# A change to a kernel

A Trainium2 kernel in raw Bass. Each change is traced through the code before it is run; then its result is given, and at the end why.

## The inputs

From the reference program:

~~~python
D_MODEL = 1024
BATCH = 1
SEQ = 256
DEPTH = 1
N_HEADS = 8
HEAD_DIM = 128
ATTN_WIDTH = N_HEADS * HEAD_DIM
ROPE_THETA = 10000.0
IDX_HEADS = 8
IDX_DIM = 64
IDX_TOPK_MAX = 256
Q_BLOCK = 32
SGU_GROUPS = 8
SGU_WIDTH = 1024
SGU_GROUP_DIM = SGU_WIDTH // SGU_GROUPS
CHUNK = 128
N_GROUPS = 4
EXPERTS_PER_GROUP = 8
N_EXPERTS = N_GROUPS * EXPERTS_PER_GROUP
TOP_K_INNER = 2
D_EXPERT = 256
NORM_EPS = 1e-6
SPLIT_SIZES = (ATTN_WIDTH, ATTN_WIDTH, ATTN_WIDTH,
               IDX_HEADS * IDX_DIM, IDX_DIM, IDX_HEADS,
               SGU_WIDTH, SGU_WIDTH,
               D_MODEL, D_MODEL)
D_IN_PROJ = sum(SPLIT_SIZES)
HEAD_DIM_2 = 64
A_HEADS = 4
B_HEADS = 4
C_HEADS = 8
C_KV_HEADS = 2
A_W = A_HEADS * HEAD_DIM_2
B_W = B_HEADS * HEAD_DIM_2
C_QW = C_HEADS * HEAD_DIM_2
C_KVW = C_KV_HEADS * HEAD_DIM_2
N_BRANCH = 3
IN_SIZES = (A_W, A_W, A_W, B_W, B_W, B_W, B_HEADS, C_QW, C_KVW, C_KVW, D_MODEL, D_MODEL, D_MODEL)
IN_COLS = sum(IN_SIZES)
MOBA_BLOCK = 256
def setup_inputs(seed=0):
    out = dict(first_inputs(seed))
    for name, value in second_inputs(seed + 1).items():
        if name != "x":
            out[name + "_2"] = value
    return out
def setup_inputs(seed=0):
    import zlib
    import numpy as np
    out = dict(_drawn_inputs(seed))
    spreads = {}
    factors = {'sgu_norm_g': 2.796,
     'b_router_group': 4.862,
     'b_router_expert': 3.831,
     'ln1_2': 2.712,
     'sinks_2': 5.041,
     'conv_b_2': 3.824,
     'ln2_2': 3.273}
    for name, (base, spread) in spreads.items():
        noise = np.random.default_rng([zlib.crc32(name.encode()), seed]).standard_normal(out[name].shape)
        drawn = base * np.exp(spread * noise) if base else spread * noise
        out[name] = __import__('jax').numpy.asarray(drawn.astype(out[name].dtype))
    for name, factor in factors.items():
        out[name] = (out[name] * factor).astype(out[name].dtype)
    return out
~~~

## The kernel

This version passes the check below. Parts that the changes do not touch are left out, as marked.

~~~python
import numpy as np
import concourse.bass as bass
from concourse import mybir
from contextlib import ExitStack
P = 128
S = 256
NT = S // P
D = 1024
KT = D // P
HEADS = 8
IDX_HEADS = 8
IDX_DIM = 64
# ... lines 13 to 17 left out
BANK = 512
UNIT = 512
# ... lines 20 to 27 left out
FFN_TILES = 22
FFN_UNITS = FFN_TILES // 2
# ... lines 30 to 32 left out
EPS = 1e-6
# ... lines 34 to 215 left out
        after = next(n for n, s in enumerate(steps) if (s.get("kind"), s.get("i")) == behind)
# ... lines 217 to 246 left out
def two_blocks(nc, a, out):
# ... lines 248 to 253 left out
    with ctx:
        def sb(name, shape, dt=fp32):
            return ctx.enter_context(nc.sbuf_tensor(name, shape, dt))
        def sem(name):
            return ctx.enter_context(nc.semaphore(name))
# ... lines 259 to 272 left out
        down_odd_a = at_kib("down_odd_a", 176, [P, 2, 2, D])
        down_odd_b = at_kib("down_odd_b", 104, [P, 2, 2, D])
        h_tok = at_kib("h_tok", 96, [P, NT, D])
# ... lines 276 to 283 left out
        v_tok = at_kib("v_tok", 136, [P, NT, D])
        su = at_kib("su", 144, [P, KT, S])
        su_tok = su[:, :, :].rearrange("p f t -> p (f t)").rearrange("p (t d) -> p t d", t=NT)
        wide_g2 = su[:, 0:4, :].rearrange("p f t -> p (f t)")
        ys_lo = at_kib("ys_lo", 144, [P, KT, S], r32)
        sv = at_kib("sv", 152, [P, NT * D])
        sv_tok = sv[:, :].rearrange("p (t d) -> p t d", t=NT)
        gate_sv = sv[:, :].rearrange("p (f t) -> p f t", t=S)
        down_hi = at_kib("down_hi", 152, [P, 2 * D], r32)
        gate_ga = at_kib("gate_ga", 160, [P, KT, S])
        ga_tok = gate_ga[:, :, :].rearrange("p f t -> p (f t)").rearrange("p (t d) -> p t d", t=NT)
        sgu_bias = gate_ga[:, 4:8, :].rearrange("p f t -> p (f t)")
# ... lines 296 to 301 stand in the diff
        choice_a, choice_b = at_kib("choice_a", 134, [P, BANK]), at_kib("choice_b", 200, [P, BANK])
        up_more = [at_kib("up_more_a", 96, [P, KT // 2, UNIT]), at_kib("up_more_b", 192, [P, KT // 2, UNIT])]
        mreg = at_kib("mreg", 168, [P, NT * D])
        xs_tok = mreg[:, :].rearrange("p (t d) -> p t d", t=NT)
        junk = mreg[:, :].rearrange("p (t d) -> p t d", t=NT)
        merged = mreg[:, :].rearrange("p (f t) -> p f t", t=S)
        rope_a = mreg[:, 0:2 * BANK].rearrange("p (b n) -> p b n", b=2)
        rope_b = mreg[:, 2 * BANK:4 * BANK].rearrange("p (b n) -> p b n", b=2)
# ... lines 310 to 314 left out
        sgu_raw = oreg[:, 0:D].rearrange("p (g s) -> p g s", g=8)
        sgu_wt = oreg[:, D:2 * D].rearrange("p (g t) -> p g t", g=8)
# ... lines 317 to 332 left out
        forget = [v_tok[:, 0, 640:D], v_tok[:, 1, 640:D], qk[:, 13 * S:13 * S + 384], qk[:, 13 * S + 384:16 * S]]
# ... lines 334 to 353 left out
        ss, ms, rstd, nwt, half_neg, ss_g, rstd2, scale_q = [cell(NT) for _ in range(8)]
        freq, sinks, b_f = cell(2), cell(8), cell(4)
        nmax, sums, rinv, esink = cell(4), cell(4), cell(4), cell(4)
        m8, top2, ss_half, gain2, half_ms = cell(16), cell(16), cell(4), cell(KT), cell(NT)
# ... lines 358 to 376 left out
        xg = [qk[:, c:c + D].rearrange("p (k c) -> p k c", k=KT) for c in (768, 2560)]
        silu_g, act_tok = qk[:, 1792:2048], qk[:, 2048:2304]
        act_feat = qk[:, 2304:2560].rearrange("p (f c) -> p f c", f=2)
        y_slots = [qk[:, c:c + D] for c in (768, 2560)]
        x_feat = [qk[:, c:c + D].rearrange("p (k t) -> p k t", k=KT) for c in (2560, 768)]
# ... lines 382 to 384 left out
        ps = ctx.enter_context(nc.psum_tensor("ps", [P, 8, BANK], fp32))
# ... lines 386 to 400 left out
        bias_out, bias_in, normf_in, lnf_in, out_done = sem("bias_out"), sem("bias_in"), sem("normf_in"), sem("lnf_in"), sem("out_done")
# ... lines 402 to 408 left out
        squares, pow_ready, xs_ready, norm_tr = sem("squares"), sem("pow_ready"), sem("xs_ready"), sem("norm_tr")
# ... lines 410 to 428 left out
        down_a, down_b, y_a, y_b, scattered = sem("down_a"), sem("down_b"), sem("y_a"), sem("y_b"), sem("scattered")
        scaled, squares_g, ms_ready, rstd_ready = sem("scaled"), sem("squares_g"), sem("ms_ready"), sem("rstd_ready")
        logf_ready, exp_f, ln_f, forget_ready, cum_ready = sem("logf_ready"), sem("exp_f"), sem("ln_f"), sem("forget_ready"), sem("cum_ready")
        esink_ready = sem("esink_ready")
        ff_up_in, ff_down_in = [sem(f"ff_up_in{n}") for n in range(2)], [sem(f"ff_down_in{n}") for n in range(2)]
# ... lines 434 to 440 stand in the diff
            def __init__(self, eng, done):
                self.eng, self.done, self.n = eng, done, 0
            def step(self, ins):
                self.n += 1
                ins.then_inc(self.done, 1)
                self.eng.wait_ge(self.done, self.n)
# ... lines 447 to 461 left out
        def wait_split(eng, n, half=1):
# ... lines 463 to 468 left out
        def col(tensor, base, u):
            if isinstance(u, int):
# ... lines 471 to 486 left out
        def staged3(n, cols=UNIT):
            return staged(n)[:, 0:KT * cols].rearrange("p (k c) -> p k c", c=cols)
        def parts(pair, cols=UNIT):
            return [w[:, 0:KT * UNIT // cols * cols].rearrange("p (k c) -> p k c", c=cols) for w in pair]
        def ff_stage(p):
            return stage_b[:, :] if p == 0 else stage2[:, 0, :]
        def ff_down_pair(u):
            if not isinstance(u, int) or u < FFN_UNITS - 2:
                return down_hi[:, :], down_lo[:, :]
            if u == FFN_UNITS - 2:
                return down_hi9[:, :], down_lo9[:, :]
            return tuple(x[:, 0:2 * D] for x in ff_pair(0))
        def ff_down_stage(p):
            return stage2[:, 1, 2 * D * p:2 * D * (p + 1)]
# ... lines 501 to 518 left out
        down_last = [x.rearrange("p k c -> p (k c)").rearrange("p (f c) -> p f c", c=D) for x in up_odd_home]
        def expert_up(p, half, j, last=False):
# ... lines 521 to 531 left out
        def expert_down(p, j, last=False):
# ... lines 533 to 541 left out
        def _(eng):
# ... lines 543 to 593 left out
            for t in range(NT):
                eng.dma_start(h_tok[:, t, :], x_view[:, t, :]).then_inc(x_in[t], 16)
# ... lines 596 to 602 left out
            def small_loads():
                for s in range(2):
                    eng.dma_start(gain2[:, 4 * s:4 * s + 4], a["norm2_g"][0, s * BANK:(s + 1) * BANK].rearrange("(p k) -> p k", k=4)).then_inc(gain2_in, 16)
# ... lines 606 to 609 left out
                eng.dma_start(sgu_bias, a["sgu_b"][0].rearrange("g t -> (g t)").unsqueeze(0).broadcast_to([P, D])).then_inc(misc_in, 16)
# ... lines 611 to 638 left out
            def load_rest(it0):
# ... lines 640 to 660 left out
                for half in range(2):
                    for j in range(QUAD):
                        cols = slice(half * BANK, (half + 1) * BANK)
                        e = QUADS * QUAD - QUAD + j
                        eng.dma_start(expert_down(1, j, True)[:, :, cols], w_down[:, e, :, cols]).then_inc(down_last_in[half], 16)
# ... lines 666 to 737 left out
            def load_ff(u, p):
                static = isinstance(u, int)
                if not static or u >= 2:
                    eng.wait_ge(ff_lo, u * 2 - 2)
                cols = slice(u * 256, u * 256 + 256) if static else bass.ds(u * 256, 256)
                for b in range(2):
                    dst = ff_stage(p).rearrange("p (k b c) -> p k b c", k=KT, b=2)[:, :, b, :]
                    eng.dma_start(dst, w_up2[b][:, :, cols]).then_inc(ff_up_in[p], 16)
                if not static or u >= 2:
                    eng.wait_ge(ffd_lo, u - 1)
                rows = slice(2 * u, 2 * u + 2) if static else bass.ds(u * 2, 2)
# ... lines 749 to 754 left out
            load_ff(1, 1)
            eng.wait_ge(h_ready, 8)
            eng.dma_start(wide_g2, a["ln_f_2"].unsqueeze(0).broadcast_to([P, D])).then_inc(lnf_in, 16)
            with eng.Fori(1, FFN_UNITS // 2) as i:
                load_ff(i * 2, 0)
# ... lines 760 to 767 stand in the diff
            eng.wait_ge(consts_ready, 3)
            def three(out, still, moving, first, last):
                mm(out, still[0], moving[0], start=first, stop=False)
                mm(out, still[0], moving[1], start=False, stop=False)
# ... lines 772 to 789 left out
            def fill_pj(s):
# ... lines 791 to 811 left out
                if s["unit"] is not None:
                    w = parts(split_pair(s["unit"]), {"pab": D, "pc": D}.get(kind, WIDTH.get(kind, UNIT)))
# ... lines 814 to 819 left out
                elif kind in ("v", "sv", "g2"):
                    last = by_tokens(bank, 0, BANK, i % 2, w, 0)
# ... lines 822 to 833 left out
                elif (kind, i) == ("wo2", 0):
                    by_tokens(bank, 0, BANK, 0, w, 0, ks=range(0, 6))
# ... lines 836 to 838 left out
                    last = by_tokens(bank, 0, BANK, 0, w, 0, ks=range(6, KT))
                elif kind in ("wo", "wo2"):
                    last = by_tokens(bank, 0, BANK, i % 2, w, 0)
# ... lines 842 to 1060 left out
            def norm(i):
                halves = [range(0, KT // 2), range(KT // 2, KT)] if i == 2 else [range(KT)]
                for t, ks in [(t, ks) for ks in halves for t in range(NT)]:
                    if i == 2:
                        eng.wait_ge(scaled, 2 * (ks.start // (KT // 2)) + t + 1)
# ... lines 1066 to 1092 left out
            def quad(r, q, p, tail=False):
# ... lines 1094 to 1137 left out
                def down(half):
                    for f in range(2):
                        for j in range(QUAD):
                            last = mm(ps[CAP * j:CAP * (j + 1), half, :], act_feat[:, f, CAP * j:CAP * (j + 1)],
                                      expert_down(p, j, final)[:, f, half * BANK:(half + 1) * BANK], start=(f == 0), stop=(f == 1),
                                      skip_group_check=True)
                    last.then_inc((down_a, down_b)[half], 1)
                def scatter(t, half):
                    return mm(ps[:, 4 + 2 * t + half, :], spread[:, t * P:(t + 1) * P],
                              y_slots[p][:, half * BANK:(half + 1) * BANK], start=False, stop=False,
# ... lines 1148 to 1183 left out
            def ffn():
                for primed in (ff_conv, ff_down):
                    eng.sem_inc(primed, 1)
                def up(u, p):
                    eng.wait_ge(ff_lo, u * 2 + 2)
                    if not isinstance(u, int) or u >= 2:
                        eng.wait_ge(ff_conv, u)
                    w = parts(ff_pair(1 - p))
# ... lines 1192 to 1194 left out
                def down(u, p):
# ... lines 1196 to 1198 left out
                    order = [(m, t, hf) for m in range(2) for t in range(NT) for hf in range(2)]
                    if isinstance(u, int) and u == FFN_UNITS - 1:
                        order = [(m, t, hf) for t in range(NT) for hf in range(2) for m in range(2)]
                    for m, t, hf in order:
                        still = [x[:, p, m, t * P:(t + 1) * P] for x in (act_hi, act_lo)]
                        c = m * D + hf * BANK
                        moving = [x[:, c:c + BANK] for x in pair]
# ... lines 1206 to 1214 stand in the diff
                    down(i * 2, 0)
                    up(i * 2 + 2, 0)
                    down(i * 2 + 1, 1)
                up(FFN_UNITS - 2, 1)
                up(FFN_UNITS - 1, 0)
                down(FFN_UNITS - 3, 0)
                down(FFN_UNITS - 2, 1)
                down(FFN_UNITS - 1, 0)
# ... lines 1223 to 1238 left out
        def _(eng):
# ... lines 1240 to 1243 left out
            def squares_of(i, t):
# ... lines 1245 to 1248 left out
                act(xs_tok[:, t, :], h_tok[:, t, :], ACT.Square, accum_out=ss[:, t:t + 1]).then_inc(squares, 1)
            def between(t):
                eng.wait_ge(scaled, 3 + t)
                act(junk[:, t, :], ps[:, 4 + 2 * t:6 + 2 * t, :].rearrange("p b n -> p (b n)"), ACT.Square,
                    accum_out=ss[:, t:t + 1]).then_inc(squares, 1)
                eng.wait_ge(squares, 3 + t)
                act(junk[:, t, :], h_tok[:, t, :], ACT.Square, accum_out=ss_g[:, t:t + 1]).then_inc(squares_g, 1)
            def norm(i):
# ... lines 1257 to 1264 left out
                for b in range(4):
                    eng.wait_ge(norm_tr, 4 * (0, None, 1, 2)[i] + b + 1)
                    for m in range(2):
                        k = 2 * b + m
                        act((raw_hi if i == 2 else x_hi)[:, k, :], ps[:, norm_bank(i, b), m * S:(m + 1) * S], ACT.Copy,
                            scale=vec[:, g0 + k:g0 + k + 1]).then_inc(xf_act, 1)
            def split(n, half):
# ... lines 1272 to 1276 left out
                cols = slice(half * u["size"] // 2, (half + 1) * u["size"] // 2)
                act(split_pair(n)[0][:, cols], staged(n)[:, cols], ACT.Copy).then_inc(hi_ready, 1)
            def split_first(half):
                eng.wait_ge(first_in[half], 16 * 3)
                size = units[units_one]["size"]
                cols = slice(half * size // 2, (half + 1) * size // 2)
                act(split_pair(units_one)[0][:, cols], staged(units_one)[:, cols], ACT.Copy).then_inc(first_hi, 1)
            def split_tiles(hi, src, f):
                act(hi[:, f:f + 2, :], src[:, f:f + 2, :], ACT.Copy).then_inc(act_split, 1)
            def evac_pj(s):
# ... lines 1287 to 1292 left out
                if kind == "v":
                    act(v_tok[:, i % 2, (i // 2) * BANK:(i // 2 + 1) * BANK], src, ACT.Copy).then_inc(free, 1)
                elif kind == "sv":
                    act(sv_tok[:, i % 2, (i // 2) * BANK:(i // 2 + 1) * BANK], src, ACT.Gelu_apprx_tanh).then_inc(free, 1)
                elif kind == "su":
                    act(su[:, 2 * i:2 * i + 2, :], two, ACT.Gelu_apprx_tanh).then_inc(free, 1)
                elif kind == "ga":
                    if i == 2:
                        eng.wait_ge(mixed, 4)
                    act(gate_ga[:, 2 * i:2 * i + 2, :], two, ACT.Tanh, scale=0.5).then_inc(free, 1)
                elif kind == "gb":
                    if i == 0:
                        eng.wait_ge(at_full, where["mix", 3] + 1)
                    act(gate_sv[:, 2 * i:2 * i + 2, :], two, ACT.Tanh, scale=0.5).then_inc(free, 1)
                elif kind == "g2":
                    dst = (su_tok, sv_tok, ga_tok)[i // 4]
                    c = (i % 4) // 2 * BANK
                    act(dst[:, i % 2, c:c + BANK], src, ACT.Tanh, scale=0.5).then_inc(free, 1)
# ... lines 1311 to 1313 left out
                elif kind == "qka" and i == 0:
                    act(qk2_feat[:, 0:2, :], two, ACT.Copy).then_inc(free, 1)
                elif kind == "kbvb":
                    if i == 1:
                        act(v_tok[:, :, 384:640], two, ACT.Copy).then_inc(free, 1)
                    else:
                        act(qk2_feat[:, 6:8, :], two, ACT.Copy).then_inc(free, 1)
                elif kind == "qbkc":
                    f, tiles = ((4, 2), (12, 1))[i]
                    act(qk2_feat[:, f:f + tiles, :], two[:, 0:tiles, :], ACT.Copy).then_inc(free, 1)
                elif kind == "qc":
                    act(qk2_feat[:, 8 + 2 * i:10 + 2 * i, :], two, ACT.Copy).then_inc(free, 1)
            def evac_at(s):
# ... lines 1327 to 1329 left out
                if kind == "xt":
                    half_square(i % 2, i // 2)
                    eng.wait_ge(at_full, n + 1)
                    act(x_feat[i % 2][:, 4 * (i // 2):4 * (i // 2) + 4, :], src.rearrange("p (k t) -> p k t", k=4), ACT.Copy).then_inc(free, 1)
# ... lines 1334 to 1338 left out
                elif kind == "xn":
                    eng.wait_ge(at_full, n + 1)
                    for m in range(2):
                        k = 2 * i + m
                        act(x_hi[:, k, :], src[:, m * S:(m + 1) * S], ACT.Copy, scale=vec[:, C_LN1 + k:C_LN1 + k + 1]).then_inc(xn_hi, 1)
                elif kind == "rrow":
                    eng.wait_ge(at_full, n + 1)
                    act(r_row[:, :], src[:, 0:S], ACT.Copy).then_inc(free, 1)
                elif kind == "sguw":
                    eng.wait_ge(at_full, n + 1)
                    act(sgu_wt[:, 4 * i:4 * i + 4, :], src.rearrange("p (g t) -> p g t", g=4), ACT.Copy).then_inc(free, 1)
                elif kind == "qk":
# ... lines 1351 to 1353 left out
                    act(lp[:, i % 2, P:384], lp[:, i % 2, P:384], ACT.Exp, bias=nmax[:, c + 1:c + 2],
                        accum_out=sums[:, c + 1:c + 2]).then_inc(exp_done, 1)
# ... lines 1356 to 1359 left out
                elif kind == "mt":
                    eng.wait_ge(at_full, n + 1)
                    t, u = i // 2, i % 2
                    act(x_hi[:, 4 * u:4 * u + 4, t * P:(t + 1) * P], src.rearrange("p (k c) -> p k c", k=4), ACT.Copy).then_inc(mt_hi, 1)
                elif kind == "pt":
# ... lines 1365 to 1367 left out
                    act(ptb[:, i % 2, :], src[:, 0:384], ACT.Copy).then_inc(free, 1)
                elif kind == "av":
                    eng.wait_ge(at_full, n + 1)
                    if i < HEADS:
                        act(ya_hi[:, i, :], src[:, 0:S], ACT.Copy).then_inc(av_hi, 1)
                    else:
                        act(o2_hi[:, out2(i - HEADS)[1], :], src[:, 0:S], ACT.Copy).then_inc(av_hi, 1)
# ... lines 1375 to 1382 left out
            def half_square(t, s):
# ... lines 1384 to 1386 left out
                act(square_junk, h_tok[:, t, s * BANK:(s + 1) * BANK], ACT.Square, scale=D ** -0.5,
                    accum_out=ss_half[:, 2 * t + s:2 * t + s + 1]).then_inc(half_squares, 1)
            def route():
                for t in range(NT):
# ... lines 1391 to 1393 left out
                    for s in range(2):
                        last = act(by_tile(xs_tok, t, s), interleaved(h_tok, t, s), ACT.Copy, scale=rstd[:, t:t + 1])
                    last.then_inc(routed_xs, 1)
                eng.wait_ge(gates_in, 1)
                for t in range(NT):
                    act(weight[:, t, :], inside[:, t, :], ACT.Exp, bias=neg_v[:, t:t + 1]).then_inc(gates_exp, 1)
                    act(g_cell[1][:, t, :], lg[:, t, 0:GROUPS], ACT.Exp, bias=neg_g[:, t:t + 1],
                        accum_out=gsum[:, t:t + 1]).then_inc(gates_exp, 1)
            def moe():
                def quads(r):
                    with eng.Fori(0, QUADS // 2) as i:
                        for p in range(2):
# ... lines 1406 to 1408 left out
                            act(spread, ps[:, 3, 0:S], ACT.Copy).then_inc(spread_ready, 1)
# ... lines 1410 to 1412 left out
                            act(act_feat, ps[:, 3, S:2 * S].rearrange("p (f c) -> p f c", f=2), ACT.Copy).then_inc(actf_ready, 1)
                            eng.wait_ge(down_a, it + 1)
                            act(y_slots[p][:, 0:BANK], ps[:, 0, :], ACT.Copy).then_inc(y_a, 1)
# ... lines 1416 to 1421 left out
                eng.dma_start(wide_g[:, :], a["norm_f_g"].unsqueeze(0).broadcast_to([P, D])).then_inc(normf_in, 16)
            def log_sigmoid():
                eng.wait_ge(exp_f, 1)
                act(lf2, logf, ACT.Exp, scale=-1.0).then_inc(exp_f, 1)
                eng.wait_ge(exp_f, 3)
                act(lf2, lf2, ACT.Ln).then_inc(ln_f, 1)
            def ff_split_up(u, p):
                eng.wait_ge(ff_up_in[p], (u - p) * 16 + 32)
                if not isinstance(u, int) or u >= 2:
# ... lines 1431 to 1433 left out
                for half in range(2):
                    cols = slice(half * KT * UNIT // 2, (half + 1) * KT * UNIT // 2)
                    act(ff_pair(1 - p)[0][:, cols], ff_stage(p)[:, cols], ACT.Copy).then_inc(ff_hi, 1)
            def ffn():
                def split_down(u, p):
                    eng.wait_ge(ff_down_in[p], (u - p) * 8 + 16)
                    if not isinstance(u, int) or u < FFN_UNITS - 2:
                        eng.wait_ge(ff_down, u + 1)
                    elif u == FFN_UNITS - 1:
                        eng.wait_ge(ff_up, u)
                    act(ff_down_pair(u)[0], ff_down_stage(p), ACT.Copy).then_inc(ffd_hi, 1)
                def unit(u, p):
                    if isinstance(u, int) and u == FFN_UNITS - 3:
                        ff_split_up(u + 2, p)
                    eng.wait_ge(ff_up, u + 1)
                    for m in range(4):
                        at = (m // 2) * FFN_TILES + m % 2
                        last = act(conv[:, p, m, :], ps[:, 2 * p + m // 2, (m % 2) * S:(m % 2 + 1) * S], ACT.Identity,
                                   bias=col(vec, C_CONVB + at, u), scale=col(vec, C_TAP2 + at, u))
                    last.then_inc(ff_tap, 1)
                    if not isinstance(u, int) or u != FFN_UNITS - 1:
# ... lines 1455 to 1458 left out
                    if isinstance(u, int) and u == FFN_UNITS - 1:
                        eng.wait_ge(ff_down, u)
                    act(act_hi[:, p, :, :].rearrange("p m t -> p (m t)"), silu_ff[:, p, :], ACT.Copy).then_inc(ff_act_hi, 1)
                    if not isinstance(u, int):
                        ff_split_up(u + 2, p)
                    elif u == FFN_UNITS - 2:
                        split_down(u + 1, 1 - p)
                ff_split_up(1, 1)
                with eng.Fori(0, (FFN_UNITS - 3) // 2) as i:
                    unit(i * 2, 0)
                    unit(i * 2 + 1, 1)
# ... lines 1470 to 1479 stand in the diff
                        split(s["unit"], s["half"])
                    elif s["unit"] == units_one and s["half"] == 0:
                        split_first(0)
                elif s["op"] == "ffsplit":
                    if s["half"] == 0:
# ... lines 1485 to 1504 left out
                elif s["op"] == "ffn":
                    ffn()
                elif s["op"] == "between":
                    between(1)
# ... lines 1509 to 1519 stand in the diff
            chain = Chain(eng, dve_done)
            step = chain.step
            def newton(y, m, tmp):
                step(tt(tmp, y, y, ALU.mult))
                step(tt(tmp, tmp, m, ALU.mult))
                step(ts(tmp, tmp, -0.5, 1.5, ALU.mult, ALU.add))
                step(tt(y, y, tmp, ALU.mult))
            def norm_tile(i, t):
                eng.wait_ge(pow_ready, (0, None, None, 4)[i] + t + 1)
                one = slice(t, t + 1)
                newton(rstd[:, one], ms[:, one], nwt[:, one])
                ts(xs_tok[:, t, :], h_tok[:, t, :], rstd[:, one], None, ALU.mult).then_inc(xs_ready, 1)
# ... lines 1532 to 1548 left out
            def split(n, half):
                u = units[n]
                cols = slice(half * u["size"] // 2, (half + 1) * u["size"] // 2)
# ... lines 1552 to 1556 left out
                tt(lo[:, cols], staged(n)[:, cols], hi[:, cols].bitcast(fp32), ALU.subtract).then_inc(lo_ready, 1)
            splits = [0]
            def split_tiles(lo, src, hi, f):
                splits[0] += 1
                eng.wait_ge(act_split, splits[0])
                tt(lo[:, f:f + 2, :], src[:, f:f + 2, :], hi[:, f:f + 2, :].bitcast(fp32), ALU.subtract).then_inc(dve_split, 1)
            def ff_split_up(u, p, halves=range(2)):
                for half in halves:
                    eng.wait_ge(ff_hi, u * 2 + half + 1)
                    cols = slice(half * KT * UNIT // 2, (half + 1) * KT * UNIT // 2)
                    hi, lo = ff_pair(1 - p)
                    tt(lo[:, cols], ff_stage(p)[:, cols], hi[:, cols].bitcast(fp32), ALU.subtract).then_inc(ff_lo, 1)
            def angles():
# ... lines 1570 to 1575 left out
                for c in (c1, c2, c3):
                    step(stt(flat(ang), flat(turns), -c, flat(ang), ALU.mult, ALU.add))
                step(ts(ang, ang, -3.1415925, 3.1415925, ALU.max, ALU.min))
                eng.sem_inc(ang_ready, 1)
                step(stt(flat(turns), flat(ang), -1.0, flat(ang), ALU.mult, ALU.max))
                step(ts(turns, turns, -1.0, float(np.pi / 2), ALU.mult, ALU.add))
# ... lines 1582 to 1590 left out
            def rope(n, tiles, idx):
# ... lines 1592 to 1598 left out
                tt(ra, src, cos_t[:, k:k + 1, :].broadcast_to([P, tiles, S]), ALU.mult)
                w = 32 if idx else 64
                for q in range(0, P, w):
                    o = q + w if (q // w) % 2 == 0 else q - w
                    last = tt(rb[o:o + w], src[q:q + w], sin_t[q:q + w, k:k + 1, :].broadcast_to([w, tiles, S]), ALU.mult)
# ... lines 1604 to 1607 left out
            def rope_key(n):
                eng.wait_ge(trig_ready, 2)
                for to in (0, IDX_DIM):
                    tt(rope_a[to:to + 64, 0, 0:S], ps[0:64, n % 4, 0:S], cos_t[0:64, 1, :], ALU.mult)
                    tt(rope_b[to + 32:to + 64, 0, 0:S], ps[0:32, n % 4, 0:S], sin_t[0:32, 1, :], ALU.mult)
                    last = tt(rope_b[to:to + 32, 0, 0:S], ps[32:64, n % 4, 0:S], sin_t[32:64, 1, :], ALU.mult)
# ... lines 1614 to 1617 left out
            def evac_pj(s):
# ... lines 1619 to 1630 left out
                elif kind == "wa" or (kind == "pab" and i % 2 == 0):
# ... lines 1632 to 1639 left out
                    stt(out, g, 1.0, new, ALU.add, ALU.mult).then_inc(free, 1)
# ... lines 1641 to 1664 left out
                elif kind in ("wo", "wo2"):
                    eng.wait_ge(pj_full, n + 1)
                    t, hf = i % 2, i // 2
# ... lines 1668 to 1676 left out
                elif kind == "qka" and i == 1:
                    eng.wait_ge(pj_full, n + 1)
                    tt(qk2_feat[:, 2:4, :], two, r_row[:, :].unsqueeze(1).broadcast_to([P, 2, S]), ALU.mult).then_inc(free, 1)
# ... lines 1680 to 1688 left out
            def router_weights():
# ... lines 1690 to 1693 left out
                tt(w_router[:, :, GROUPS:], raw_expert, gain.broadcast_to([P, KT, EXPERTS]), ALU.mult).then_inc(router_ready, 1)
            def first_rstd(t):
                eng.wait_ge(router_pow, t + 1)
                one = slice(t, t + 1)
                newton(rstd[:, one], ms[:, one], nwt[:, one])
                eng.sem_inc(router_rstd, 1)
            def choose(t, src, free):
                one = slice(t, t + 1)
# ... lines 1702 to 1770 left out
            def evac_at(s):
# ... lines 1772 to 1790 left out
                elif kind == "av":
# ... lines 1792 to 1798 left out
                    tt(lo, src[:, 0:S], hi.bitcast(fp32), ALU.subtract).then_inc(free, 1)
# ... lines 1800 to 1890 left out
            def topk(r):
# ... lines 1892 to 1901 left out
                if r == TOPK_ROUNDS - 1:
                    step(ts(key_mask, work, -2e38, None, ALU.is_le))
                    step(ts(key_mask, key_mask, 1.0, -NEG, ALU.subtract, ALU.mult))
                    eng.sem_inc(picked, 1)
            def sgunorm():
# ... lines 1907 to 1910 left out
                for t in range(NT):
                    for hf in range(2):
                        last = eng.bn_stats(st[:, t, hf, :], sv_tok[:, t, hf * BANK:(hf + 1) * BANK])
# ... lines 1914 to 1918 left out
                step(ts(ms, mv[:, :, 1], EPS, None, ALU.add))
                eng.sem_inc(sgu_var, 1)
                eng.wait_ge(sgu_pow, 1)
                newton(rstd, ms, nwt)
                for t in range(NT):
                    ts(sv_tok[:, t, :], sv_tok[:, t, :], mv[:, t, 0:1], rstd[:, t:t + 1], ALU.subtract, ALU.mult).then_inc(sgu_normed, 1)
            def moe():
# ... lines 1926 to 1932 left out
                def products(it, p):
                    eng.wait_ge(silu_ready, it + 1)
                    tt(act_tok, silu_g, ps[:, 2, S:2 * S], ALU.mult).then_inc(act_ready, 1)
                    eng.wait_ge(down_b, it + 1)
                    eng.tensor_copy(y_slots[p][:, BANK:2 * BANK], ps[:, 1, :]).then_inc(y_b, 1)
# ... lines 1938 to 1947 left out
                with eng.If(passes > 1):
                    with eng.Fori(1, passes) as r:
                        flat = rank.rearrange("p t e -> p (t e)")
                        ts(flat, flat, float(CAP), None, ALU.subtract).then_inc(pos_updated, 1)
# ... lines 1952 to 1955 left out
                for hf in range(2):
                    half = slice(hf * BANK, (hf + 1) * BANK)
                    eng.wait_ge(*((left_scat, passes * NT), (scat0, passes * QUADS))[hf])
                    tt(h_tok[:, 0, half], ps[:, 4 + hf, :], wide_g[:, half], ALU.mult).then_inc(scaled, 1)
                    if hf == 1:
                        eng.wait_ge(scattered, passes * QUADS + 1)
                    eng.wait_ge(scaled, 2 * hf + 1)
                    tt(h_tok[:, 1, half], ps[:, 6 + hf, :], wide_g[:, half], ALU.mult).then_inc(scaled, 1)
            def ffn():
                def split_down(u, p):
                    eng.wait_ge(ffd_hi, u + 1)
                    hi, lo = ff_down_pair(u)
                    tt(lo, ff_down_stage(p), hi.bitcast(fp32), ALU.subtract).then_inc(ffd_lo, 1)
                def unit(u, p):
                    if isinstance(u, int) and u == FFN_UNITS - 3:
                        ff_split_up(u + 2, p)
                    eng.wait_ge(ff_tap, u + 1)
                    for d, tap in ((1, C_TAP1), (2, C_TAP0)):
                        for m in range(4):
# ... lines 1975 to 1977 left out
                            last = stt(part, src, w, part, ALU.mult, ALU.add)
# ... lines 1979 to 1981 left out
                    if not isinstance(u, int) or u != FFN_UNITS - 1:
                        split_down(u, p)
                    eng.wait_ge(ff_silu, u + 1)
                    tt(silu_ff[:, p, :], silu_ff[:, p, :], conv[:, p, 2:4, :].rearrange("p m t -> p (m t)"),
# ... lines 1986 to 1988 left out
                    tt(flat(act_lo), silu_ff[:, p, :], flat(act_hi).bitcast(fp32), ALU.subtract).then_inc(ff_act_lo, 1)
                    if not isinstance(u, int):
                        ff_split_up(u + 2, p)
                    elif u == FFN_UNITS - 2:
                        split_down(u + 1, 1 - p)
                ff_split_up(1, 1)
                with eng.Fori(0, (FFN_UNITS - 3) // 2) as i:
                    unit(i * 2, 0)
                    unit(i * 2 + 1, 1)
                unit(FFN_UNITS - 3, 0)
# ... lines 1999 to 2009 stand in the diff
                step(tt(nwt, rstd, rstd, ALU.mult))
                eng.wait_ge(squares_g, 2)
                step(tt(ms, ss_g, nwt, ALU.mult))
                step(ts(ms, ms, 1.0 / D, EPS, ALU.mult, ALU.add))
                eng.sem_inc(ms_ready, 1)
                eng.wait_ge(pow_ready, 4)
                newton(rstd2, ms, nwt)
                step(tt(rstd2, rstd2, rstd, ALU.mult))
                eng.sem_inc(rstd2_ready, 1)
                for t in range(NT):
                    ts(xs_tok[:, t, :], h_tok[:, t, :], rstd2[:, t:t + 1], None, ALU.mult).then_inc(xn_ready, 1)
                step(ts(scale_q, rstd2, SCALE2, None, ALU.mult))
            def rescale():
                eng.wait_ge(norm_tr, 8)
                for t in range(NT):
# ... lines 2025 to 2037 stand in the diff
                        split(s["unit"], s["half"])
                elif s["op"] == "latesplit":
                    split(s["unit"], s["half"])
                elif s["op"] == "trig":
# ... lines 2042 to 2069 left out
        def _(eng):
# ... lines 2071 to 2077 left out
            step(eng.memset(half_neg, -0.5))
# ... lines 2079 to 2086 left out
            def power(count, tile=slice(0, NT)):
                eng.wait_ge(squares, count)
                step(eng.tensor_scalar(ms[:, tile], ss[:, tile], 1.0 / D, EPS, ALU.mult, ALU.add))
                eng.tensor_tensor(rstd[:, tile], ms[:, tile], half_neg[:, tile], ALU.pow).then_inc(pow_ready, 1)
            def turns_of_angles():
# ... lines 2092 to 2097 left out
                step(eng.tensor_scalar(turns, ang, float(1 / (2 * np.pi)), magic, ALU.mult, ALU.add))
# ... lines 2099 to 2101 left out
            for s in steps:
                kind, i = s.get("kind"), s["i"] if "i" in s else 0
                if s["op"] == "split" and s["pool"]:
                    n, half = s["unit"], s["half"]
                    cols = slice(half * units[n]["size"] // 2, (half + 1) * units[n]["size"] // 2)
# ... lines 2107 to 2111 left out
                    eng.tensor_tensor(lo[:, cols], staged(n)[:, cols], hi[:, cols].bitcast(fp32),
                                      ALU.subtract).then_inc(pool_lo_ready, 1)
                elif s["op"] in ("norm", "normtile") and i != 2:
                    before = {0: 0, 3: 4}[i]
                    for t in ((0,) if s["op"] == "normtile" else range(0 if i == 0 else 1, NT)):
                        power(before + t + 1, slice(t, t + 1))
                    if i == 0:
                        turns_of_angles()
                elif s["op"] == "between":
                    power(4)
                    eng.wait_ge(ms_ready, 1)
# ... lines 2123 to 2129 stand in the diff
                    if t == 0:
                        eng.wait_ge(half_squares, NT)
                        step(eng.tensor_scalar(half_ms, ss_half[:, 0:2 * NT:2], EPS, None, ALU.add))
                    eng.wait_ge(half_squares, 3 + t)
                    step(eng.tensor_tensor(ms[:, one], ss_half[:, 2 * t + 1:2 * t + 2], half_ms[:, one], ALU.add))
                    eng.tensor_tensor(rstd[:, one], ms[:, one], half_neg[:, one], ALU.pow).then_inc(router_pow, 1)
                elif kind in ("kiwi", "qi", "q", "k"):
# ... lines 2137 to 2146 left out
                    eng.tensor_tensor(dst, ra, rb, ALU.add).then_inc(rope_added, 1)
# ... lines 2148 to 2161 left out
                elif s["op"] == "sgunorm":
                    eng.wait_ge(sgu_var, 1)
                    eng.tensor_tensor(rstd, ms, half_neg, ALU.pow).then_inc(sgu_pow, 1)
# ... lines 2165 to 2170 left out
                elif kind == "pab" and i % 2 == 1:
                    t, c = i // 4, (i // 2) % 2 * BANK
                    eng.wait_ge(gated, i // 2 + 1)
                    eng.tensor_tensor(merged2[:, t, c:c + BANK], merged2[:, t, c:c + BANK], sv_tok[:, t, c:c + BANK],
                                      ALU.add).then_inc(pab_added, 1)
def kernel(**inputs):
# ... lines 2177 to 2184 left out
    y = nc.dram_tensor("out_y", (1, S, D), mybir.dt.float32, kind="ExternalOutput").ap()
# ... lines 2186 to 2188 left out
~~~

## The check

Each version is built for the chip and then run in the instruction-level simulator with its race detector on. The run must end, and the outputs must be finite and agree with the reference within bounds. A version can fail by a data race, a semaphore race, a deadlock, NaN or inf, wrong values, a read of memory that it has not written, or a refusal by the build. The simulator fills memory that was never written with NaN and refuses most reads of bytes that still belong to an earlier tile.

## Change 1, to the kernel above

~~~diff
--- before.py
+++ after.py
@@ -296,6 +296,7 @@
         down_lo = at_kib("down_lo", 160, [P, 2 * D], r32)
         down_hi9 = at_kib("down_hi9", 32, [P, 2 * D], r32)
         down_lo9 = at_kib("down_lo9", 40, [P, 2 * D], r32)
+        out_tiles = out[0].rearrange("(t p) d -> p t d", p=P)
         y_tok = at_kib("y_tok", 104, [P, NT, D])
         y_junk = at_kib("y_junk", 112, [P, NT, D])
         wide_g = at_kib("wide_g", 0, [P, D])
@@ -434,7 +435,7 @@
         ff_hi, ff_lo, ffd_hi, ffd_lo = sem("ff_hi"), sem("ff_lo"), sem("ffd_hi"), sem("ffd_lo")
         ff_act_hi, ff_act_lo = sem("ff_act_hi"), sem("ff_act_lo")
         ff_up, ff_tap, ff_half, ff_conv, ff_silu, ff_act, ff_down = sem("ff_up"), sem("ff_tap"), sem("ff_half"), sem("ff_conv"), sem("ff_silu"), sem("ff_act"), sem("ff_down")
-        ff_down0 = sem("ff_down0")
+        last_bank, last_squares, last_pow = sem("last_bank"), sem("last_squares"), sem("last_pow")
         y_ready = [sem(f"y_ready{n}") for n in range(NT)]
         block = ctx.enter_context(nc.Block())
         class Chain:
@@ -760,8 +761,10 @@
                 load_ff(i * 2 + 1, 1)
             load_ff(FFN_UNITS - 1, 0)
             eng.wait_ge(y_ready[0], 1)
-            eng.dma_start(out[0].rearrange("(t p) d -> p t d", p=P)[:, 0, :], y_tok[:, 0, :]).then_inc(out_done, 16)
-            eng.wait_ge(out_done, 16 * NT)
+            eng.dma_start(out_tiles[:, 0, :], y_tok[:, 0, :]).then_inc(out_done, 16)
+            eng.wait_ge(y_ready[1], 1)
+            eng.dma_start(out_tiles[:, 1, 0:BANK], y_tok[:, 1, 0:BANK]).then_inc(out_done, 16)
+            eng.wait_ge(out_done, 16 * 3)
         @block.tensor
         def _(eng):
             mm = eng.matmul
@@ -1206,9 +1209,10 @@
                         for b, f in ((0, 0), (0, 1), (1, 0)):
                             last = mm(ps[:, 4 + 2 * t + hf, :], still[b], moving[f], start=False, stop=False,
                                       skip_group_check=True)
-                        if isinstance(u, int) and u == FFN_UNITS - 1 and (m, t, hf) == (1, 0, 1):
-                            last.then_inc(ff_down0, 1)
-                    last.then_inc(ff_down, 1)
+                        if isinstance(u, int) and u == FFN_UNITS - 1 and m == 1:
+                            last.then_inc(last_bank, 1)
+                    if not isinstance(u, int) or u < FFN_UNITS - 1:
+                        last.then_inc(ff_down, 1)
                 up(0, 0)
                 with eng.Fori(0, (FFN_UNITS - 3) // 2) as i:
                     up(i * 2 + 1, 1)
@@ -1470,10 +1474,10 @@
                 unit(FFN_UNITS - 3, 0)
                 unit(FFN_UNITS - 2, 1)
                 unit(FFN_UNITS - 1, 0)
-                for t in range(NT):
-                    eng.wait_ge((ff_down0, ff_down)[t], (1, FFN_UNITS + 1)[t])
-                    act(y_junk[:, t, :], ps[:, 4 + 2 * t:6 + 2 * t, :].rearrange("p b n -> p (b n)"), ACT.Square,
-                        accum_out=ss[:, t:t + 1]).then_inc(squares, 1)
+                for b in range(4):
+                    eng.wait_ge(last_bank, b + 1)
+                    act(y_junk[:, b // 2, b % 2 * BANK:(b % 2 + 1) * BANK], ps[:, 4 + b, :], ACT.Square, scale=D ** -0.5,
+                        accum_out=ss_half[:, b:b + 1]).then_inc(last_squares, 1)
             for s in steps:
                 if s["op"] == "split":
                     if s["unit"] not in (units_one, units_one + 1):
@@ -1509,11 +1513,8 @@
                 elif s["op"] == "normtile":
                     squares_of(s["i"], 0)
                 elif s["op"] == "last":
-                    eng.wait_ge(rstd_ready, 2)
-                    eng.wait_ge(scaled, 6)
-                    act(y_tok[:, 1, BANK:D], h_tok[:, 1, BANK:D], ACT.Copy, scale=rstd[:, 1:2]).then_inc(y_ready[1], 1)
                     eng.wait_ge(y_ready[1], 2)
-                    eng.dma_start(out[0].rearrange("(t p) d -> p t d", p=P)[:, 1, :], y_tok[:, 1, :]).then_inc(out_done, 16)
+                    eng.dma_start(out_tiles[:, 1, BANK:D], y_tok[:, 1, BANK:D]).then_inc(out_done, 16)
         @block.vector
         def _(eng):
             tt, ts, stt = eng.tensor_tensor, eng.tensor_scalar, eng.scalar_tensor_tensor
@@ -1999,11 +2000,12 @@
                 unit(FFN_UNITS - 2, 1)
                 unit(FFN_UNITS - 1, 0)
                 eng.wait_ge(lnf_in, 16)
-                for t in range(NT):
-                    eng.wait_ge(squares, 7 + t)
-                    tt(h_tok[:, t, :], ps[:, 4 + 2 * t:6 + 2 * t, :].rearrange("p b n -> p (b n)"), wide_g2,
-                       ALU.mult).then_inc(scaled, 1)
-                    last_norm(t)
+                for b in range(4):
+                    eng.wait_ge(last_squares, b + 1)
+                    cols = slice(b % 2 * BANK, (b % 2 + 1) * BANK)
+                    tt(h_tok[:, b // 2, cols], ps[:, 4 + b, :], wide_g2[:, cols], ALU.mult).then_inc(scaled, 1)
+                    if b % 2 == 1:
+                        last_norm(b // 2)
             def between_norm():
                 eng.wait_ge(pow_ready, 3)
                 newton(rstd, ms, nwt)
@@ -2025,13 +2027,13 @@
                     last = ts(h_tok[:, t, :], h_tok[:, t, :], rstd[:, t:t + 1], None, ALU.mult)
                 step(last)
             def last_norm(t):
-                eng.wait_ge(pow_ready, 7 + t)
-                eng.wait_ge(scaled, 5 + t)
+                eng.wait_ge(last_pow, t + 1)
                 one = slice(t, t + 1)
-                newton(rstd[:, one], ms[:, one], nwt[:, one])
-                eng.sem_inc(rstd_ready, 1)
-                n = (D, BANK)[t]
-                ts(y_tok[:, t, 0:n], h_tok[:, t, 0:n], rstd[:, one], None, ALU.mult).then_inc(y_ready[t], 1)
+                step(ts(nwt[:, one], rstd[:, one], rstd[:, one], ms[:, one], ALU.mult, ALU.mult))
+                step(ts(nwt[:, one], nwt[:, one], -0.5, 1.5, ALU.mult, ALU.add))
+                eng.wait_ge(scaled, 6 + 2 * t)
+                for c in ((slice(0, D),), (slice(0, BANK), slice(BANK, D)))[t]:
+                    ts(y_tok[:, t, c], h_tok[:, t, c], rstd[:, one], nwt[:, one], ALU.mult, ALU.mult).then_inc(y_ready[t], 1)
             for s in steps:
                 if s["op"] == "split" and not s["pool"]:
                     if s["unit"] not in (units_one, units_one + 1) and not s.get("late"):
@@ -2123,7 +2125,12 @@
                     eng.tensor_tensor(rstd2, ms, half_neg, ALU.pow).then_inc(pow_ready, 1)
                 elif s["op"] == "last":
                     for t in range(NT):
-                        power(7 + t, slice(t, t + 1))
+                        one = slice(t, t + 1)
+                        eng.wait_ge(last_squares, 2 * t + 1)
+                        step(eng.tensor_scalar(half_ms[:, one], ss_half[:, 2 * t:2 * t + 1], EPS, None, ALU.add))
+                        eng.wait_ge(last_squares, 2 * t + 2)
+                        step(eng.tensor_tensor(ms[:, one], ss_half[:, 2 * t + 1:2 * t + 2], half_ms[:, one], ALU.add))
+                        eng.tensor_tensor(rstd[:, one], ms[:, one], half_neg[:, one], ALU.pow).then_inc(last_pow, 1)
                 elif s["op"] == "route" or (kind, i) == ("xt", 2):
                     t = 1 if s["op"] == "route" else 0
                     one = slice(t, t + 1)
~~~

### Trace

1. Diff inventory.
- Names: `out_tiles` is a DRAM view. `ff_down0` goes; `last_bank`, `last_squares` and `last_pow` come.
- SP: stores tile 0, then tile 1 columns 0:512, and waits for 48 on `out_done`.
- PE: last unit increments `last_bank` per finished bank and no longer increments `ff_down`.
- ACT: four bank-wide squares from PSUM banks 4..7 into `y_junk` and `ss_half`; the "last" op keeps only a wait and a DMA of tile 1 columns 512:1024.
- DVE: four bank-wide products into `h_tok`, and a shortened `last_norm`.
- Pool: the mean is built from `ss_half` through `half_ms` and `ms` to `rstd`, incrementing `last_pow`.

2. PE counting. With `u == FFN_UNITS - 1` the order is t, hf, m, so the visits are (0,0,0), (1,0,0), (0,0,1), (1,0,1), ... as (m,t,hf). `last` is the third matmul of the visit, and m == 1 is the second and final visit to bank `4 + 2 * t + hf`. `last_bank` therefore reaches 1, 2, 3, 4 as banks 4, 5, 6, 7 finish. The Trainium skill's TensorE page says matmuls complete in program order, so each value also covers the earlier matmuls.

3. Does losing the last `ff_down` increment starve a wait? It is primed to 1 and units 0..9 add 10, so it ends at 11. The removed ACT wait wanted `FFN_UNITS + 1` = 12. The remaining printed waits are `u + 1` for u up to 8 (9), and `eng.wait_ge(ff_down, u)` with u = 10 (10). Both are reached; the inner lines of PE `down` and of the omitted helper lines are not printed. `ff_down0` had one waiter, which is deleted.

4. PSUM collisions. ACT waits `last_bank` b+1 and reads bank 4+b while PE may write only bank 5+b or later. DVE waits `last_squares` b+1, hence ACT has finished reading bank 4+b before DVE reads it; ACT is then at a later bank. For b=0: PE on 5 or later, DVE on 4, ACT on 5 only after `last_bank` 2. For b=3 PE is done. No two engines meet in a bank.

5. SBUF writes that move earlier. `y_junk` occupies 112..120 KiB, its tile 1 being 116..120. Formerly tile 0 was written once all of t=0 was finished, with PE still reading both down-weight tiles for t=1. Now tile 0's first half starts while PE works on bank 5, and tile 1's first half (116..118) while PE works on bank 7. Could PE still be reading those bytes? Its operands are `ff_down_pair(10)`, the first 2*D columns of `ff_pair(0)`, and `act_hi`, `act_lo`. Bank 5 and banks 6, 7 use the same weight columns (c = m*D + hf*BANK), so the weights cannot share bytes with tile 0 without having raced in the base. The homes of `ff_pair` and `act_hi` are left out, so 116..118 against them remains an unseen point; no printed line places either there.

6. `h_tok` (96..104 KiB). DVE writes tile 0's first half during bank 5 and tile 1's first half during bank 7. The printed final PE operands do not name `h_tok`, and the base already overwrote tile 0 while PE ran t=1. ACT no longer reads `h_tok` at the end. `y_tok` tile 0 is written after `last_pow` 1, which needs `last_squares` 2, hence `last_bank` 2: the old bound. `y_tok` tile 1 needs bank 7 finished.

7. `ss_half` reuse. It has 4 columns, and b = 0..3 writes each once. Earlier Pool reads fed `router_pow`, on which DVE `first_rstd` waits, and the mixture and second block follow through DVE, PE and ACT. The old reads precede the new writes.

8. Pool arithmetic. For t=0: wait `last_squares` 1, `half_ms[0] = ss_half[0] + EPS`; wait 2, `ms[0] = ss_half[1] + half_ms[0]`. For t=1: waits 3 and 4, columns 2 and 3. `scale=D ** -0.5` inside Square gives x*x/D, so the sum is mean + EPS, the value `power` formed. Both Pool writes pass through `step`, so the pow reads settled cells. `half_neg` is constant. Pool touches column 1 of `rstd` and `ms` while DVE may read column 0: disjoint bytes. All are SBUF operands, legal for GpSimd.

9. DVE refinement. First `step`: nwt = rstd * rstd * ms, with two fp32 [P,1] pointer scalars; the Vector page asks only that they share a dtype. Second: nwt = 1.5 - 0.5*nwt. Output: h * rstd * nwt, algebraically the old Newton step. Is same-engine read-after-write guarded, which the Trainium skill's VectorE page says DRAIN does not ensure? `step` waits on its own completion after each write of nwt, and `h_tok` has `scaled`.

10. `scaled` values. The mixture adds 4. Products b=0,1 bring 6, and `last_norm(0)` waits 6. Products b=2,3 bring 8, and `last_norm(1)` waits 8. `lnf_in` is still waited before the first use of `wide_g2`. Earlier ACT waits on `scaled` stop at 4, so are unaffected.

11. Removed counts. `squares` and `pow_ready` ended at 8; now they end at 6, and the values 7 and 8 were wanted only in deleted lines. `rstd_ready` reaching 2 was waited only in the deleted ACT block among printed lines.

12. Outputs. `y_ready[0]` gets one increment. `y_ready[1]` gets two, both from DVE: columns 0:512 first, then 512:1024. SP's wait for 1 can be met only by the first, since the VectorE queue is strict FIFO and both increments come from it; ACT waits 2. Did the old form mix ACT and DVE increments here? Yes, and that mixture is gone, so the new wait for 1 is unambiguous. The three DMAs cover disjoint regions and 48 is the full sum, so a partial count cannot satisfy it.

13. Cycle check. PE's last unit waits on none of the new semaphores. ACT needs PE, Pool needs ACT, DVE needs ACT and Pool, and ACT's last DMA needs DVE after all squares are issued. No cycle. Semaphores grow by 2 net; the total cannot be formed.

14. Weighing. Counts, values and bank order all close. The riskiest new access is ACT's square of bank 6 into `y_junk` tile 1 while PE works on bank 7. `eng.wait_ge(last_bank, b + 1)` closes its PSUM side, and only unseen addresses leave its SBUF side open. The forecast is a pass.

Verdict before the run: it passes the check (chance of passing: 86 in 100).

### Result

The version passed the check. It also gave the right result on a Trainium2 chip.

## Why change 1 passed

A near version failed with a data race:

~~~text
PsumBankConflict: PSUM bank conflict (core 0): Activation READ(ps) and the earlier DVE READ(ps) both use PSUM bank 4, partitions 0-31, and nothing orders them: the earlier instruction is DVE instruction #742 and engine Activation is only synchronized with DVE instructions through #741.
Prior Instruction I-8199 : DVE TensorTensor wait:S[ff_down0]>=1 out=[dt.float32@h_tok_58_set:[[2048, 128], [1, 1024]]] in=[dt.float32@ps_set+2048:[[4096, 128], [1, 1024]], dt.float32@su_65_set:[[2048, 128], [1, 1024]]] op=AluOpType.mult  update:S[scaled]++1
[cut]
~~~

From that version to this one (the hunks that bear on the fault; 2 others are left out):

~~~diff
--- before.py
+++ after.py
@@ -436,6 +436,5 @@
         ff_act_hi, ff_act_lo = sem("ff_act_hi"), sem("ff_act_lo")
         ff_up, ff_tap, ff_half, ff_conv, ff_silu, ff_act, ff_down = sem("ff_up"), sem("ff_tap"), sem("ff_half"), sem("ff_conv"), sem("ff_silu"), sem("ff_act"), sem("ff_down")
-        ff_down0, ff_down1 = sem("ff_down0"), sem("ff_down1")
-        last_squares, last_pow = sem("last_squares"), sem("last_pow")
+        last_bank, last_squares, last_pow = sem("last_bank"), sem("last_squares"), sem("last_pow")
         y_ready = [sem(f"y_ready{n}") for n in range(NT)]
         block = ctx.enter_context(nc.Block())
@@ -1211,9 +1210,8 @@
                             last = mm(ps[:, 4 + 2 * t + hf, :], still[b], moving[f], start=False, stop=False,
                                       skip_group_check=True)
-                        if isinstance(u, int) and u == FFN_UNITS - 1 and (m, t, hf) == (1, 0, 1):
-                            last.then_inc(ff_down0, 1)
-                        if isinstance(u, int) and (u, m, t, hf) == (FFN_UNITS - 1, 1, 1, 0):
-                            last.then_inc(ff_down1, 1)
-                    last.then_inc(ff_down, 1)
+                        if isinstance(u, int) and u == FFN_UNITS - 1 and m == 1:
+                            last.then_inc(last_bank, 1)
+                    if not isinstance(u, int) or u < FFN_UNITS - 1:
+                        last.then_inc(ff_down, 1)
                 up(0, 0)
                 with eng.Fori(0, (FFN_UNITS - 3) // 2) as i:
@@ -1477,11 +1475,8 @@
                 unit(FFN_UNITS - 2, 1)
                 unit(FFN_UNITS - 1, 0)
-                eng.wait_ge(ff_down0, 1)
-                act(y_junk[:, 0, :], ps[:, 4:6, :].rearrange("p b n -> p (b n)"), ACT.Square, scale=D ** -0.5,
-                    accum_out=ss_half[:, 0:1]).then_inc(last_squares, 1)
-                eng.wait_ge(ff_down1, 1)
-                act(y_junk[:, 1, 0:BANK], ps[:, 6, :], ACT.Square, scale=D ** -0.5, accum_out=ss_half[:, 1:2]).then_inc(last_squares, 1)
-                eng.wait_ge(ff_down, FFN_UNITS + 1)
-                act(y_junk[:, 1, BANK:D], ps[:, 7, :], ACT.Square, scale=D ** -0.5, accum_out=ss_half[:, 2:3]).then_inc(last_squares, 1)
+                for b in range(4):
+                    eng.wait_ge(last_bank, b + 1)
+                    act(y_junk[:, b // 2, b % 2 * BANK:(b % 2 + 1) * BANK], ps[:, 4 + b, :], ACT.Square, scale=D ** -0.5,
+                        accum_out=ss_half[:, b:b + 1]).then_inc(last_squares, 1)
             for s in steps:
                 if s["op"] == "split":
@@ -2006,12 +2001,10 @@
                 unit(FFN_UNITS - 1, 0)
                 eng.wait_ge(lnf_in, 16)
-                eng.wait_ge(ff_down0, 1)
-                tt(h_tok[:, 0, :], ps[:, 4:6, :].rearrange("p b n -> p (b n)"), wide_g2, ALU.mult).then_inc(scaled, 1)
-                eng.wait_ge(ff_down1, 1)
-                tt(h_tok[:, 1, 0:BANK], ps[:, 6, :], wide_g2[:, 0:BANK], ALU.mult).then_inc(scaled, 1)
-                last_norm(0, (slice(0, D),))
-                eng.wait_ge(ff_down, FFN_UNITS + 1)
-                tt(h_tok[:, 1, BANK:D], ps[:, 7, :], wide_g2[:, BANK:D], ALU.mult).then_inc(scaled, 1)
-                last_norm(1, (slice(0, BANK), slice(BANK, D)))
+                for b in range(4):
+                    eng.wait_ge(last_squares, b + 1)
+                    cols = slice(b % 2 * BANK, (b % 2 + 1) * BANK)
+                    tt(h_tok[:, b // 2, cols], ps[:, 4 + b, :], wide_g2[:, cols], ALU.mult).then_inc(scaled, 1)
+                    if b % 2 == 1:
+                        last_norm(b // 2)
             def between_norm():
                 eng.wait_ge(pow_ready, 3)
~~~

The easiest break was two engines reading one PSUM bank at once. ACT squares `ps[:, 4 + b, :]` and DVE multiplies the same bank. The deciding rule is in the message and the Trainium skill's PSUM page, which agree: two engines on one bank and quadrant must be ordered, reads against reads included. Here DVE does `eng.wait_ge(last_squares, b + 1)`, an increment that ACT's square of that bank posts on completion. PE is kept off by `eng.wait_ge(last_bank, b + 1)`: each increment rides on the last matmul into its bank, and matmuls complete in order.

In the near version both engines waited for `ff_down0` to reach 1, and each then read `ps[:, 4:6, :]`. That orders both behind PE and neither behind the other. The message names this pair: an Activation read of bank 4 and the DVE TensorTensor with `wait:S[ff_down0]>=1`. Its `ff_down1` and `ff_down` waits left banks 6 and 7 exposed in the same way, though no message names them. The kernel before the change had DVE wait `squares, 7 + t`, behind ACT's square.

The sums also hold. `scaled` goes from 4 to 6 and 8, matching `6 + 2 * t`, and the three stores give 48. This version passed on the chip; no chip run of the near version is shown.

The trace in hindsight. The forecast was right. Step 4 decided it, taking ACT before DVE on each bank through `last_squares`. Step 5 is false in "Bank 5 and banks 6, 7 use the same weight columns": with `c = m * D + hf * BANK`, banks 5 and 7 use 512:1024 and 1536:2048, while bank 6 uses 0:512 and 1024:1536. Its comparison with the base survives, since banks 6 and 7 together read every column. Steps 3 and 5 rested partly on left-out lines: the start of PE `down`, and the homes of `ff_pair` and the activation tiles. The simulator pass settles both doubts for the checker: no missing `ff_down` count and no race on `y_junk`. It also settles that the build accepts the semaphores of step 13.

To carry over. When a two-bank PSUM read is split per bank, or its waits are renamed, check that each reader is ordered against the other reader of that bank as well as against the matmul. A shared wait on the producer does not order two readers.
